# A change to a kernel

A Trainium2 kernel in raw Bass. Each change is traced through the code before it is run; then its result is given, and at the end why.

## The inputs

From the reference program:

~~~python
D_MODEL = 4096
BATCH = 1
SEQ = 256
DEPTH = 1
MIX_WIDTH = D_MODEL
BRANCH_WIDTH = MIX_WIDTH // 4
HEAD_DIM = 128
N_FOX_HEADS = BRANCH_WIDTH // HEAD_DIM
N_SB_HEADS = BRANCH_WIDTH // HEAD_DIM
SSM_GROUP = 16
N_SSM_GROUPS = BRANCH_WIDTH // SSM_GROUP
SSM_STATE = 64
LRU_BLOCKS = 16
LRU_BLOCK = BRANCH_WIDTH // LRU_BLOCKS
CONV_WIDTH = 4
LRU_C = 8.0
Q_BLOCK = 128
RMS_EPS = 1e-6
N_IN = 12 * BRANCH_WIDTH + N_FOX_HEADS
kernel_name = "hybrid_fox_sb_s5_rglru_parallel"
~~~

The reference program's inputs, by name, type and shape:

~~~text
x: float32 [1, 256, 4096]
g_pre: float32 [1, 4096]
w_in: float32 [1, 4096, 12296]
b_forget: float32 [1, 8]
ssm_a_re: float32 [1, 64, 64]
ssm_a_im: float32 [1, 64, 64]
ssm_log_dt: float32 [1, 64]
ssm_b_re: float32 [1, 64, 64, 16]
ssm_b_im: float32 [1, 64, 64, 16]
ssm_c_re: float32 [1, 64, 16, 64]
ssm_c_im: float32 [1, 64, 16, 64]
ssm_d: float32 [1, 1024]
w_glu: float32 [1, 1024, 1024]
b_glu: float32 [1, 1024]
conv_w: float32 [1, 4, 1024]
conv_b: float32 [1, 1024]
w_rgate: float32 [1, 16, 64, 64]
b_rgate: float32 [1, 1024]
w_igate: float32 [1, 16, 64, 64]
b_igate: float32 [1, 1024]
lru_lambda: float32 [1, 1024]
w_out: float32 [1, 4096, 4096]
g_post: float32 [1, 4096]
~~~

## The kernel

This version passes the check below. Parts that the changes do not touch are left out, as marked.

~~~python
import math
from contextlib import ExitStack
import concourse.bass as bass
from concourse import mybir
F32 = mybir.dt.float32
F32R = mybir.dt.float32r
BF16 = mybir.dt.bfloat16
ACT = mybir.ActivationFunctionType
ALU = mybir.AluOpType
AX = mybir.AxisListType
P = 128
D = 4096
T = 256
TT = T // P
NK = D // P
BW = D // 4
FT = BW // P
BLK = 512
JB = BLK // P
KC = 2
CH = NK // KC
CW = KC * BLK
RING = 4
LEAD = RING - 1
STATE, HG = 64, 16
SJ = 4
N_IN_BLOCKS = 24
N_OUT_BLOCKS = D // BLK
N_BLOCKS = N_IN_BLOCKS + N_OUT_BLOCKS
B_SRC, B_QK, B_V, B_G1, B_G2, B_OUT = 0, 4, 12, 16, 20, 24
EPS = 1e-6
QK_SCALE = float(P) ** -0.25
LRU_C = 8.0
ROUND = 1.5 * 2.0 ** 23
TWO_PI = 6.283185
PI_1 = 6.28125
PI_2 = 0.0019350051879882812
PI_3 = 2.0 * math.pi - 6.28125 - 0.0019350051879882812
NEG = -1.0e30
SSM0, LRU0, FOX0, SB0, KEY0 = 0, FT, 2 * FT, 3 * FT, 4 * FT
PC = {}
_at = 0
for _name, _n in (("g_pre", NK), ("a_re", 32), ("a_im", 32), ("log_dt", 32), ("b_forget", TT * FT),
                  ("ssm_d", FT), ("lam", FT), ("lru", FT * 9)):
    PC[_name] = (_at, _at + _n)
    _at += _n
NPAR = _at
TAP0, CONV_B, B_R, B_I, LOG_A, B_GLU = 0, 4, 5, 6, 7, 8
def hybrid_trunk(nc, x, par, bt, ct, wfg, wglu, wri, gpost, wall, out):
    ctx = ExitStack()
    with ctx:
        def sb(name, shape, dt=F32):
            return ctx.enter_context(nc.sbuf_tensor(name, shape, dt))
        def sem(name):
            return ctx.enter_context(nc.semaphore(name))
        acts = sb("acts", [P, NK, 2 * T], F32R)
        w_raw = sb("w_raw", [P, RING, CW])
        w_hi = sb("w_hi", [P, RING, CW], F32R)
        w_lo = sb("w_lo", [P, RING, CW], F32R)
        br = sb("br", [P, 6 * FT, T])
        vals = sb("vals", [P, TT, 2 * BW])
        cross = sb("cross", [P, JB, T])
        scr = sb("scr", [P, 5120])
        pars = sb("pars", [P, NPAR])
        small = sb("small", [P, 147])
        wf = sb("wf", [P, 2 * NK * FT + P], F32R)
        later = sb("later", [P, 2 * P])
        upto = sb("upto", [P, P])
        stacked = sb("stacked", [P, 32], BF16)
        head_sel = sb("head_sel", [P, 2], BF16)
        dec_rows = sb("dec_rows", [96, T], BF16)[:, :]
        ident = sb("ident", [P, P])
        ident_b = sb("ident_b", [P, P], BF16)
        causal_b = sb("causal_b", [P, P], BF16)
        strict_b = sb("strict_b", [P, P], BF16)
        main = ctx.enter_context(nc.psum_tensor("main", [P, 4, BLK], F32))
        side = ctx.enter_context(nc.psum_tensor("side", [P, 4, BLK], F32))
        x_rows = br[:, 0:32, :].rearrange("p (a k) t -> p a (k t)", a=TT)
        mixed = br[:, 0:32, :].rearrange("p (a k) t -> p a (k t)", a=TT)
        g_rows = br[:, 32:48, :].rearrange("p k t -> p (k t)")
        x_late = [vals[:, :, :].rearrange("p a n -> p (a n)"), scr[:, 0:D]]
        wf_raw = scr[:, 0:256].rearrange("p (k n) -> p k n", k=NK)
        wf_parts = wf[:, 0:2 * NK * FT].rearrange("p (k r n) -> p k r n", k=NK, r=2)
        fl_sel = small[0:2 * FT, 64:64 + FT]
        s5tmp = scr[:, 256:800].rearrange("p (n f) -> p n f", n=17)
        vflat = vals[:, :, :].rearrange("p a n -> p (a n)")
        s5_m1, s5_m2, s5_g = vflat[:, 0:512], vflat[:, 512:1024], vflat[:, 1024:1536]
        s5_h = [vflat[:, 1536:2048], vflat[:, 2048:2560], scr[:, 256:768], scr[:, 4400:4912]]
        s5_sin = [vflat[:, 2560:3072], vflat[:, 3072:3584]]
        s5_cos = [vflat[:, 3584:3840], vflat[:, 3840:4096]]
        rows = cross[:, :, :].rearrange("p j t -> p (j t)").rearrange("p (a n) -> p a n", a=TT)
        turned = main[:, 2:4, :].rearrange("p b (j t) -> p (b j) t", t=T)
        s5par = scr[:, D:D + FT * 5 * SJ].rearrange("p (f n) -> p f n", f=FT)
        ROWS = 96
        logf = scr[:, 4912:4912 + TT * ROWS].rearrange("p (a n) -> p a n", a=TT)
        dec_mid = scr[0:ROWS, 768:896].bitcast(BF16)
        dec_r1, dec_r2 = scr[0:ROWS, 2816:3072], scr[0:ROWS, 3072:3328]
        steps_t = scr[:, 3328:3328 + T]
        s5_bt = scr[:, 0:256].rearrange("p (r s) -> p r s", r=2)
        s5_ct = scr[:, 1024:1280].rearrange("p (j r h) -> p j r h", j=SJ, r=2)
        s5_cp = scr[:, 1280:1536].rearrange("p (j r h) -> p j r h", j=SJ, r=2)
        s5_u = scr[:, 1536:1792]
        s5_a, s5_k, s5_f, s5_q = (scr[:, 1792 + T * n:1792 + T * (n + 1)] for n in range(4))
        s5_c = [scr[:, 2816 + 128 * n:2816 + 128 * (n + 1)].rearrange("p (j h) -> p j h", j=SJ)
                for n in range(4)]
        glu_w = scr[:, 0:1024].rearrange("p (k n) -> p k n", k=FT)
        lru_w = scr[:, 1024:1280].rearrange("p (r n) -> p r n", r=2)
        lru_x, lru_xc = scr[:, 1280:1536], scr[:, 1536:1792]
        lru_ri = scr[:, 1792:2304]
        lru_a, lru_th, lru_s = scr[:, 2304:2560], scr[:, 2560:2816], scr[:, 2816:3072]
        glu_z = scr[:, 3072:5120].rearrange("p (n t) -> p n t", n=FT)
        at_q = scr[:, 0:256]
        at_v = scr[:, 256:512].rearrange("p (a d) -> p a d", a=TT)
        at_p, at_pt = scr[:, 896:1280], scr[:, 1280:1664]
        at_e, at_sp, at_r = scr[:, 1664:2048], scr[:, 2048:2432], scr[:, 2432:2816]
        sumsq, ms, rs_a, rs_b, rstd = (small[:, 4 * n:4 * n + 4] for n in range(5))
        rstd_qk = small[:, 18:20]
        s5_now = small[:, 20:40]
        lru_now = small[:, 40:49]
        ones = later[:, 0:1].to_broadcast([P, T])
        row_max, row_sum, row_inv = small[:, 54:56], small[:, 56:58], small[:, 58:60]
        ss_new, ss_all = small[:, 60:62], small[:, 62:64]
        fl_cross, fl_rows = scr[:, 3584:3840], scr[:, 3840:4096]
        fl_z, fl_e = (small[:, 112 + 16 * n:128 + 16 * n].rearrange("p (a n) -> p a n", a=TT)
                      for n in range(2))
        log_a = [scr[:, 4352 + 8 * n:4360 + 8 * n] for n in range(4)]
        def col(name, n=None):
            a, b = PC[name]
            return pars[:, a:b] if n is None else pars[:, a + n:a + n + 1]
        lru_par = col("lru").rearrange("p (f n) -> p f n", f=FT)
        halves = [(a, h) for a in range(TT) for h in range(2)]
        HW, QW = D // 2, D // 4
        pieces = [(a, q * QW, (q + 1) * QW) for a in range(TT) for q in range(4)]
        pieces[-1:] = [(TT - 1, 3 * QW, 3 * QW + BLK), (TT - 1, 3 * QW + BLK, D)]
        x_in = [sem(f"x_in{n}") for n in range(D // BLK)]
        par_in, wf_in = sem("par_in"), sem("wf_in")
        raw_in = [sem(f"raw_in{n}") for n in range(RING)]
        hi_ready, lo_ready = sem("hi_ready"), sem("lo_ready")
        w_used = sem("w_used")
        tm_done = sem("tm_done")
        bank_free = sem("bank_free")
        t_done, t_free = sem("t_done"), sem("t_free")
        squared, rms_act, rms_dve = sem("squared"), sem("rms_act"), sem("rms_dve")
        xt_done, u_hi, u_lo = sem("xt_done"), sem("u_hi"), sem("u_lo")
        consts, const_steps = sem("consts"), sem("const_steps")
        pa, pd = sem("pa"), sem("pd")
        wf_hi, wf_lo0, wf_lo = sem("wf_hi"), sem("wf_lo0"), sem("wf_lo")
        fl_mm, fl_act, fl_dve = sem("fl_mm"), sem("fl_act"), sem("fl_dve")
        bt_in, ct_in, p5_ready, su_ready = sem("bt_in"), sem("ct_in"), sem("p5_ready"), sem("su_ready")
        s5_ang, s5_frac, s5_trig, s5_cosd = sem("s5_ang"), sem("s5_frac"), sem("s5_trig"), sem("s5_cosd")
        s5_cq, s5_cprime = sem("s5_cq"), sem("s5_cprime")
        s5_bmm, s5_cmm, s5_dve, s5_done, side_free = (sem(n) for n in
                                                      ("s5_bmm", "s5_cmm", "s5_dve", "s5_done", "side_free"))
        gelu_done, wg_in, wr_in = sem("gelu_done"), sem("wg_in"), sem("wr_in")
        lru_v, lru_mm, lru_act, lru_done = sem("lru_v"), sem("lru_mm"), sem("lru_act"), sem("lru_done")
        glu_mm, glu_sig, glu_applied = sem("glu_mm"), sem("glu_sig"), sem("glu_applied")
# ... lines 157 to 167 left out
        N_CONST = 8
        FOX_AT, SB_AT = (4, 9), (0, 7)
        LRU_AT = (1, 8)
        C_AT = CH - 1
        TURN_AT, TRIG_AT = (CH - 2, 0, 3, 6), (0, 1, 4, 7)
        V_READ = B_G1 * TT
        IN_FREE = N_IN_BLOCKS * TT
        T_GATE = B_V
        T_AT = 1
        block = ctx.enter_context(nc.Block())
        @block.sync
        def _(sp):
            def load_x(n):
                for a in range(TT):
                    sp.dma_start(x_rows[:, a, n * BLK:(n + 1) * BLK],
                                 x[a * P:(a + 1) * P, n * BLK:(n + 1) * BLK]).then_inc(x_in[n], 16)
            def load(b, c):
                sp.dma_start(w_raw[:, c % RING, :],
                             wall[bass.ds(b, 1), :, c * CW:(c + 1) * CW].rearrange("b p n -> (b p) n")
                             ).then_inc(raw_in[c % RING], 16)
# ... lines 188 to 195 left out
            for c in range(CH):
                sp.wait_ge(lo_ready, c + 1)
                load((c + RING) // CH, (c + RING) % CH)
                if c + 4 < D // BLK:
                    load_x(c + 4)
            with sp.Fori(1, N_BLOCKS - 1) as b:
                for c in range(CH):
                    sp.wait_ge(lo_ready, b * CH + c + 1)
# ... lines 204 to 212 left out
        def _(pe):
# ... lines 214 to 231 left out
            def in_bank(b):
                def free(a):
                    if not isinstance(b, int) or b > 0:
                        pe.wait_ge(bank_free, b * TT + (a + 1 - TT))
                return free
            def chunk_in(b, c):
                chunk_tm(b, c, 0, in_bank(b))
            def turn_rows(b, n):
                pe.wait_ge(bank_free, b * TT + TT)
                if not isinstance(n, int) or n > 0:
                    pe.wait_ge(t_free, n)
                for j in range(JB):
                    for a in range(TT):
                        tr = pe.transpose(main[:, 2 + j // 2, (j % 2) * T + a * P:(j % 2) * T + (a + 1) * P],
                                          rows[:, a, j * P:(j + 1) * P], ident[:, :])
                tr.then_inc(t_done, 1)
            def turn(k):
                if k % JB == 0:
                    pe.wait_ge(x_in[k // JB], 16 * TT)
                if k >= 4:
                    pe.wait_ge(u_lo, k - 3)
                for a in range(TT):
                    tr = pe.transpose(side[:, k % 4, a * P:(a + 1) * P], x_rows[:, a, k * P:(k + 1) * P],
                                      ident[:, :])
                tr.then_inc(xt_done, 1)
            pe.wait_ge(consts, N_CONST)
            def warm(n):
                for _ in range(n):
                    pe.matmul(main[:, 3, 0:P], ident_b[:, :], ident_b[:, :], start=True, stop=True)
            warm(10)
            for k in range(4):
                turn(k)
            warm(30)
            for c in range(CH):
                for k in range(max(KC * c + 2, 4), min(KC * c + 4, NK)):
                    turn(k)
                pe.wait_ge(u_lo, KC * (c + 1))
                chunk_in(0, c)
            pe.wait_ge(wf_lo, 1)
            for k in range(NK):
                mm = pe.matmul(side[:, 3, :], wf[:, 2 * k * FT:2 * k * FT + P], acts[:, k, :], start=(k == 0),
                               stop=(k == NK - 1))
            mm.then_inc(fl_mm, 1)
            def src_block(i):
                def token_logits():
                    pe.wait_ge(fl_dve, 1)
                    for a in range(TT):
                        mm = pe.matmul(side[:, 2, a * FT:(a + 1) * FT], fl_rows[0:2 * FT, a * P:(a + 1) * P],
                                       fl_sel, start=True, stop=True)
                    mm.then_inc(fl_mm, 1)
                def forget_sums():
                    pe.wait_ge(lf_ready, 3)
                    pe.matmul(side[0:ROWS, 1, 0:P], logf[:, 0, :], upto[:, :], start=True, stop=True)
                    pe.matmul(side[0:ROWS, 1, P:T], logf[:, 0, :], later[:, 0:P], start=True, stop=False)
                    pe.matmul(side[0:ROWS, 1, P:T], logf[:, 1, :], upto[:, :], start=False,
                              stop=True).then_inc(dec_mm, 1)
                for c in range(CH):
                    if c == T_AT:
                        turn_rows(i - 1, i - 1)
                    if c == 3 and isinstance(i, int):
                        token_logits()
                    if c == 9 and isinstance(i, int):
                        forget_sums()
                    chunk_in(i, c)
            src_block(1)
            with pe.Fori(2, B_QK - B_SRC) as i:
                src_block(i)
            with pe.Fori(0, B_V - B_QK) as i:
                def s5_inputs():
                    pe.wait_ge(side_free, i + 1)
                    pe.wait_ge(su_ready, i + 1)
                    pe.wait_ge(bt_in, i * 64 + 64)
                    for r in range(2):
                        for j in range(SJ):
                            rows = slice(32 * j, 32 * j + 32)
                            mm = pe.matmul(side[:, j, r * T:(r + 1) * T], s5_bt[rows, r, :],
                                           s5_u[rows, :], start=True, stop=True)
                            if r == 1:
                                mm.then_inc(s5_bmm, 1)
                def s5_outputs():
                    pe.wait_ge(s5_cprime, i + 1)
                    pe.wait_ge(s5_done, i * SJ + SJ)
                    for r in range(2):
                        for j in range(SJ):
                            mm = pe.matmul(side[32 * j:32 * j + 32, 0, 0:T], s5_cp[:, j, r, :],
                                           s5_h[j][:, r * T:(r + 1) * T], start=(r == 0), stop=(r == 1))
                    mm.then_inc(s5_cmm, 1)
                for c in range(CH):
                    if c == 0:
                        s5_inputs()
                    if c == C_AT:
                        s5_outputs()
                    if c == T_AT:
                        turn_rows(i + (B_QK - 1), i + (B_QK - 1))
                    chunk_in(i + B_QK, c)
            def v_block(i):
                for c in range(CH):
                    if c == T_AT and isinstance(i, int):
                        turn_rows(B_V - 1, B_V - 1)
                    for a, at in enumerate(LRU_AT):
                        if c == at + 3:
                            pe.wait_ge(wr_in, i * 32 + 16 * (a + 1))
                            pe.wait_ge(lru_v, i * 18 + (9 * a + 6))
                            for r in range(2):
                                mm = pe.matmul(side[:, 0, r * T:(r + 1) * T], lru_w[:, r, :], lru_xc[:, :],
                                               start=True, stop=True)
                            mm.then_inc(lru_mm, 1)
                            pe.wait_ge(wg_in, i * 32 + 16 * (a + 1))
                            pe.wait_ge(gelu_done, 1)
                            for k in range(FT):
                                mm = pe.matmul(side[:, 1, 0:T], glu_w[:, k, :], br[:, SSM0 + k, :],
                                               start=(k == 0), stop=(k == FT - 1))
                            mm.then_inc(glu_mm, 1)
                    chunk_in(i + B_V, c)
            v_block(0)
            with pe.Fori(1, B_G1 - B_V) as i:
                v_block(i)
            def transposes(h):
                pe.transpose(side[:, 1, 0:P], at_p[:, 0:P], ident[:, :])
                pe.transpose(side[:, 1, P:2 * P], at_p[:, P:2 * P], ident[:, :])
                pe.transpose(side[:, 1, 2 * P:3 * P], at_p[:, 2 * P:3 * P], ident[:, :]).then_inc(at_tr, 1)
            def weighted_values(h):
                pe.wait_ge(at_ptd, h + 1)
                pe.wait_ge(vs_ready, h + 1)
                pe.matmul(side[:, 2, 0:T], at_v[:, 0, :], at_pt[:, 0:T], start=True, stop=False)
                pe.matmul(side[:, 2, P:T], at_v[:, 1, :], at_pt[:, T:3 * P], start=False,
                          stop=True).then_inc(at_out, 1)
            pe.wait_ge(t_free, T_GATE)
            def fox_block(i):
                for c in range(CH):
                    if c == T_AT and not isinstance(i, int):
                        turn_rows(i + (B_G1 - 1), i + (T_GATE - 1))
                    for a in range(2):
                        h = i * 2 + a
                        if c == FOX_AT[a]:
                            pe.wait_ge(qs_ready, h + 1)
                            pe.wait_ge(sel_ready, i + 1)
                            pe.wait_ge(dec_dve, 4)
                            select = head_sel[0:ROWS, a:a + 1].to_broadcast([ROWS, P])
                            key = br[:, KEY0 + h, :]
                            q0, q1 = side[:, 0, 0:P], side[:, 0, P:3 * P]
                            pe.matmul(q0, at_q[:, 0:P], key[:, 0:P], start=True, stop=False)
                            pe.matmul(q0, select, dec_rows[:, 0:P], start=False, stop=False)
                            pe.matmul(q0, ident_b[:, :], causal_b[:, :], start=False, stop=True)
                            pe.matmul(q1, at_q[:, P:T], key[:, :], start=True, stop=False)
                            pe.matmul(q1, select, dec_rows[:, :], start=False, stop=False)
                            pe.matmul(side[:, 0, 2 * P:3 * P], ident_b[:, :], causal_b[:, :],
                                      start=False, stop=True).then_inc(at_scores, 1)
                        if c == FOX_AT[a] + 4:
                            pe.wait_ge(at_norm, i * 4 + 2 * a + 2)
                            transposes(h)
                        if c == FOX_AT[a] + 5:
                            weighted_values(h)
                    chunk_in(i + B_G1, c)
            fox_block(0)
            with pe.Fori(1, B_G2 - B_G1) as i:
                fox_block(i)
            with pe.Fori(0, B_OUT - B_G2) as i:
                for c in range(CH):
                    for a in range(2):
                        h = i * 2 + (FT + a)
                        if c == SB_AT[a]:
                            pe.wait_ge(qs_ready, h + 1)
                            key = br[:, KEY0 + h, :]
                            q0, q1 = side[:, 0, 0:P], side[:, 0, P:3 * P]
                            pe.matmul(q0, at_q[:, 0:P], key[:, 0:P], start=True, stop=False)
                            pe.matmul(q0, ident_b[:, :], strict_b[:, :], start=False, stop=True)
                            pe.matmul(q1, at_q[:, P:T], key[:, :], start=True, stop=False)
                            pe.matmul(side[:, 0, 2 * P:3 * P], ident_b[:, :], strict_b[:, :],
                                      start=False, stop=True).then_inc(at_scores, 1)
                        if c == SB_AT[a] + 6:
                            pe.wait_ge(at_exp, i * 2 + (2 * FT + a + 1))
                            transposes(h)
                        if c == SB_AT[a] + 7:
                            weighted_values(h)
                    if c == T_AT:
                        turn_rows(i + (B_G2 - 1), i + (T_GATE + B_G2 - B_G1 - 1))
                    chunk_in(i + B_G2, c)
            def out_block(n, u):
                for c in range(CH):
                    if isinstance(n, int) and n == 0 and c == T_AT:
                        turn_rows(B_OUT - 1, T_GATE + B_OUT - B_G1 - 1)
                    chunk_tm(n + B_OUT, c, 2 * u,
                             in_bank(B_OUT) if isinstance(n, int) and n == 0 else
                             lambda a: pe.wait_ge(bank_free, n * TT + (IN_FREE - 2 * TT + a + 1)),
                             mixed_parts=isinstance(n, int) and n == 0)
            def last_block(n, u):
                for c in range(CH - RING):
                    chunk_tm(n + B_OUT, c, 2 * u,
                             lambda a: pe.wait_ge(bank_free, n * TT + (IN_FREE - 2 * TT + a + 1)))
                for a in range(TT):
                    for c in range(CH - RING, CH):
                        pe.wait_ge(lo_ready, (n + B_OUT) * CH + c + 1)
                        for kk in range(KC):
                            k, s = KC * c + kk, c % RING
                            u_h, u_l = acts[:, k, a * P:(a + 1) * P], acts[:, k, T + a * P:T + (a + 1) * P]
                            wh, wl = w_hi[:, s, kk * BLK:(kk + 1) * BLK], w_lo[:, s, kk * BLK:(kk + 1) * BLK]
                            pe.matmul(main[:, 2 * u + a, :], u_h, wh, start=False, stop=False)
                            pe.matmul(main[:, 2 * u + a, :], u_h, wl, start=False, stop=False)
                            mm = pe.matmul(main[:, 2 * u + a, :], u_l, wh, start=False, stop=(k == NK - 1))
                    mm.then_inc(tm_done, 1)
            out_block(0, 0)
            pe.wait_ge(t_free, T_GATE + B_OUT - B_G1)
            with pe.Fori(0, (N_OUT_BLOCKS - 2) // 2) as ii:
                out_block(ii * 2 + 1, 1)
                out_block(ii * 2 + 2, 0)
            last_block(N_OUT_BLOCKS - 1, 1)
        @block.scalar
        def _(act):
            def high(b, c):
                act.wait_ge(raw_in[c % RING], b * (16 * CH // RING) + 16 * (c // RING + 1))
                if not (isinstance(b, int) and b * CH + c < RING):
                    act.wait_ge(w_used, b * CH + (c - RING + 1))
                act.activation(w_hi[:, c % RING, :], w_raw[:, c % RING, :], ACT.Copy).then_inc(hi_ready, 1)
            def take_rows(b, place, func, scale):
                for a in range(TT):
                    if a < TT - 1:
                        act.wait_ge(tm_done, b * (TT - 1) + a + 1)
                    else:
                        act.wait_ge(w_used, b * CH + CH)
                    act.activation(place(a), main[:, a, :], func, scale=scale[:, a:a + 1]).then_inc(bank_free, 1)
            def take_turned(n):
                act.wait_ge(t_done, n + 1)
                act.activation(br[:, bass.ds(n * JB, JB), :], turned, ACT.Copy).then_inc(t_free, 1)
            in_rows = lambda a: rows[:, a, :]
            act.dma_start(pars[:, :], par).then_inc(par_in, 16)
            act.wait_ge(consts, 2)
            act.activation(small[:, 145:146], small[:, 144:145], ACT.Copy)
            def square_half(a, h):
                for n in range(h * JB, (h + 1) * JB):
                    act.wait_ge(x_in[n], 16 * TT)
                if (a, h) != (0, 0):
                    act.wait_ge(squared, 2 * a + h)
                act.activation(scr[:, 1024:1024 + HW], x_rows[:, a, h * HW:(h + 1) * HW], ACT.Square,
                               accum_out=sumsq[:, 2 * a + h:2 * a + h + 1]).then_inc(squared, 1)
            def take_high(k):
                act.wait_ge(xt_done, k + 1)
                act.activation(acts[:, k, 0:T], side[:, k % 4, 0:T], ACT.Copy,
                               scale=col("g_pre", k)).then_inc(u_hi, 1)
            tmp = lambda n: s5tmp[:, n, :]
# ... lines 472 to 477 left out
            for c in range(CH):
# ... lines 479 to 486 left out
                if c == 3:
                    act.wait_ge(wf_in, 16)
                    act.activation(wf_parts[:, :, 0, :], wf_raw, ACT.Copy).then_inc(wf_hi, 1)
                if 4 <= c < 12 and c % 2:
                    square_half((c - 5) // 4, (c - 5) // 2 % 2)
                if c == 12:
                    act.wait_ge(rms_dve, 2)
                    act.activation(rs_a[:, 0:TT], ms[:, 0:TT], ACT.Sqrt).then_inc(rms_act, 1)
                if c == 6:
                    act.wait_ge(pd, 9)
                    act.activation(tmp(4), tmp(1), ACT.Exp).then_inc(pa, 1)
                    act.activation(tmp(5), tmp(1), ACT.Tanh, scale=0.5).then_inc(pa, 1)
                if c == 8:
                    act.activation(tmp(6), tmp(3), ACT.Sin, scale=TWO_PI).then_inc(pa, 1)
                    act.activation(tmp(7), tmp(3), ACT.Sin, scale=TWO_PI / 2).then_inc(pa, 1)
                if c == CH - 1:
                    act.wait_ge(rms_dve, 8)
                    take_rows(0, in_rows, ACT.Copy, rstd)
            act.wait_ge(fl_mm, 1)
            act.activation(fl_cross[0:2 * FT, :], side[0:2 * FT, 3, T:2 * T], ACT.Copy).then_inc(fl_act, 1)
            def load_inputs(f):
                for j in range(SJ):
                    rows = slice(32 * j, 32 * j + 32)
                    act.dma_start(s5_bt[rows, :, :], bt[bass.ds(f, 1), rows, j * 2 * P:(j + 1) * 2 * P]
                                  .rearrange("f p (r s) -> (f p) r s", r=2)).then_inc(bt_in, 16)
            def turns(f, j):
                act.wait_ge(p5_ready, f + 1)
                turn = s5_now[:, j:j + 1]
                act.activation(s5_a, steps_t, ACT.Copy, scale=turn).then_inc(s5_ang, 1)
                act.activation(s5_k, steps_t, ACT.Copy, scale=turn, bias=ROUND).then_inc(s5_ang, 1)
                act.wait_ge(s5_ang, f * (3 * SJ) + 3 * j + 2)
                act.activation(s5_k, s5_k, ACT.Copy, bias=-ROUND).then_inc(s5_ang, 1)
            act.wait_ge(wf_lo, 1)
            load_inputs(0)
            def src_block(i):
                for c in range(CH):
                    high(i, c + LEAD)
                    if c == T_AT + 1:
                        take_turned(i - 1)
                    if c == 5 and isinstance(i, int):
                        act.wait_ge(fl_dve, 3)
                        act.activation(fl_e, fl_z, ACT.Abs).then_inc(fl_act, 1)
                        act.wait_ge(fl_act, 2)
                        act.activation(fl_e, fl_e, ACT.Exp, scale=-1.0).then_inc(fl_act, 1)
                        act.wait_ge(fl_act, 3)
                        act.activation(fl_e, fl_e, ACT.Ln, bias=1.0).then_inc(fl_act, 1)
                    if c == 10 and isinstance(i, int):
                        act.wait_ge(dec_mm, 1)
                        act.activation(dec_rows, side[0:ROWS, 1, 0:T], ACT.Copy, scale=-1.0).then_inc(dec_neg, 1)
                    if c == CH - 1:
                        take_rows(i, in_rows, ACT.Copy, rstd)
            src_block(1)
            with act.Fori(2, B_QK - B_SRC) as i:
                src_block(i)
            turns(0, 0)
            def s5_block(i):
                def tables(j):
                    act.wait_ge(s5_frac, i * SJ + j + 1)
                    if j >= 2:
                        act.wait_ge(s5_done, i * SJ + j - 1)
                    act.activation(s5_sin[j % 2][:, 0:T], s5_f, ACT.Sin, scale=-TWO_PI).then_inc(s5_trig, 1)
                    act.activation(s5_sin[j % 2][:, T:2 * T], s5_f, ACT.Sin, scale=TWO_PI).then_inc(s5_trig, 1)
                    act.activation(s5_q, s5_f, ACT.Sin, scale=TWO_PI / 2).then_inc(s5_trig, 1)
                    act.wait_ge(s5_trig, i * 4 * SJ + 4 * j + 3)
                    act.activation(s5_q, s5_q, ACT.Square, scale=math.sqrt(2.0)).then_inc(s5_trig, 1)
                    act.wait_ge(s5_trig, i * 4 * SJ + 4 * j + 4)
                    act.activation(s5_cos[j % 2], s5_q, ACT.Identity, scale=-1.0, bias=1.0).then_inc(s5_cosd, 1)
                for c in range(CH):
                    if c == TRIG_AT[0]:
                        tables(0)
                    high(i + B_QK, c + LEAD)
                    if c == 0:
                        act.dma_start(s5_ct, ct[bass.ds(i, 1), :, :].rearrange("f p n -> (f p) n")
                                      .rearrange("p (j r h) -> p j r h", j=SJ, r=2)).then_inc(ct_in, 16)
                    if c in TRIG_AT[1:]:
                        tables(TRIG_AT.index(c))
                    if c in TURN_AT[1:]:
                        turns(i, TURN_AT.index(c))
                    if c == TURN_AT[0] and not isinstance(i, int):
                        turns(i + 1, 0)
                    if c == 5 and not isinstance(i, int):
                        act.wait_ge(s5_bmm, i * SJ + SJ)
                        load_inputs(i + 1)
                    if c == T_AT + 1:
                        take_turned(i + (B_QK - 1))
                    if c == CH - 1:
                        take_rows(i + B_QK, in_rows, ACT.Copy, rstd_qk)
            with act.Fori(0, B_V - B_QK - 1) as i:
                s5_block(i)
            s5_block(B_V - B_QK - 1)
            act.wait_ge(side_free, FT + 1)
            act.activation(br[:, SSM0:SSM0 + FT, :], br[:, SSM0:SSM0 + FT, :],
                           ACT.Gelu_apprx_tanh).then_inc(gelu_done, 1)
            def v_block(i):
                for c in range(CH):
                    high(i + B_V, c + LEAD)
                    if c == T_AT + 1 and isinstance(i, int):
                        take_turned(B_V - 1)
                    for a, at in enumerate(LRU_AT):
                        f = i * 2 + a
                        if c == at:
                            act.dma_start(glu_w, wglu[bass.ds(f, 1), :, :].rearrange("f p n -> (f p) n")
                                          .rearrange("p (k n) -> p k n", k=FT)).then_inc(wg_in, 16)
                            act.dma_start(lru_w, wri[bass.ds(f, 1), :, :].rearrange("f p n -> (f p) n")
                                          .rearrange("p (r n) -> p r n", r=2)).then_inc(wr_in, 16)
                        if c == at + 3:
                            act.wait_ge(lru_mm, f + 1)
                            act.activation(lru_ri[:, 0:T], side[:, 0, 0:T], ACT.Sigmoid,
                                           bias=lru_now[:, B_R:B_R + 1]).then_inc(lru_act, 1)
                            act.activation(lru_ri[:, T:2 * T], side[:, 0, T:2 * T], ACT.Sigmoid,
                                           bias=lru_now[:, B_I:B_I + 1]).then_inc(lru_act, 1)
                            act.wait_ge(lru_act, i * 12 + 6 * a + 1)
                            act.activation(lru_a, lru_ri[:, 0:T], ACT.Exp,
                                           scale=lru_now[:, LOG_A:LOG_A + 1]).then_inc(lru_act, 1)
                            act.activation(lru_th, lru_ri[:, 0:T], ACT.Tanh,
                                           scale=lru_now[:, LOG_A:LOG_A + 1]).then_inc(lru_act, 1)
                            act.wait_ge(lru_act, i * 12 + 6 * a + 3)
                            act.activation(lru_s, lru_a, ACT.Square).then_inc(lru_act, 1)
                        if c == at + 5:
                            act.wait_ge(lru_v, i * 18 + 9 * a + 7)
                            act.activation(lru_s, lru_s, ACT.Sqrt, scale=-1.0).then_inc(lru_act, 1)
                            act.wait_ge(glu_mm, f + 1)
                            act.wait_ge(par_in, 16)
                            act.activation(glu_z[:, f, :], side[:, 1, 0:T], ACT.Sigmoid,
                                           bias=lru_now[:, B_GLU:B_GLU + 1]).then_inc(glu_sig, 1)
                    if c == CH - 1:
                        take_rows(i + B_V, lambda a: vals[:, a, bass.ds(i * BLK, BLK)], ACT.Copy, rstd)
            v_block(0)
            with act.Fori(1, B_G1 - B_V) as i:
                v_block(i)
            def copy_weights(h):
                act.wait_ge(at_tr, h + 1)
                act.activation(at_pt, side[:, 1, 0:3 * P], ACT.Copy).then_inc(at_ptd, 1)
            def take_gate(b):
                act.wait_ge(t_done, b - (B_G1 - T_GATE))
                take_rows(b, in_rows, ACT.Silu, rstd)
            def fox_block(i):
                for c in range(CH):
                    high(i + B_G1, c + LEAD)
                    for a in range(2):
                        h = i * 2 + a
                        if c == FOX_AT[a] + 1:
                            act.wait_ge(at_max, h + 1)
                            act.activation(at_p[:, 0:P], side[:, 0, 0:P], ACT.Exp, bias=row_max[:, 0:1],
                                           accum_out=row_sum[:, 0:1]).then_inc(at_exp, 1)
                            act.activation(at_p[:, P:3 * P], side[:, 0, P:3 * P], ACT.Exp, bias=row_max[:, 1:2],
                                           accum_out=row_sum[:, 1:2]).then_inc(at_exp, 1)
                        if c == FOX_AT[a] + 4:
                            copy_weights(h)
                    if c == CH - 2:
                        act.activation(small[:, 146:147], later[:, 0:1], ACT.Silu)
                    if c == CH - 1:
                        take_gate(i + B_G1)
            fox_block(0)
            with act.Fori(1, B_G2 - B_G1) as i:
                fox_block(i)
            def mix_high(c):
                for k in range(KC * c, KC * (c + 1)):
                    act.wait_ge(t_free, T_GATE + k // JB + 1)
                    act.activation(acts[:, k, 0:T], br[:, k, :], ACT.Copy).then_inc(mix_hi, 1)
            def sb_block(i):
                for c in range(CH):
                    high(i + B_G2, c + LEAD)
                    if isinstance(i, int) and 0 < c < CH - 1:
                        act.wait_ge(w_used, (B_OUT - 1) * CH + c)
                        mix_high(c - 1)
                    for a in range(2):
                        h = i * 2 + (FT + a)
                        if c == SB_AT[a] + 1:
                            act.wait_ge(at_scores, h + 1)
                            act.activation(at_e, side[:, 0, 0:3 * P], ACT.Abs).then_inc(sb_act, 1)
                            act.wait_ge(sb_act, i * 6 + 3 * a + 1)
                            act.activation(at_e, at_e, ACT.Exp, scale=-1.0).then_inc(sb_act, 1)
                            act.wait_ge(sb_act, i * 6 + 3 * a + 2)
                            act.activation(at_e, at_e, ACT.Ln, bias=1.0).then_inc(sb_act, 1)
                        if c == SB_AT[a] + 3:
                            act.wait_ge(sb_dve, i * 8 + 4 * a + 4)
                            act.activation(at_p, at_e, ACT.Exp).then_inc(at_exp, 1)
                        if c == SB_AT[a] + 6:
                            copy_weights(h)
                    if c == CH - 2:
                        act.activation(small[:, 146:147], later[:, 0:1], ACT.Silu)
                    if c == CH - 1:
                        take_gate(i + B_G2)
            with act.Fori(0, B_OUT - B_G2 - 1) as i:
                sb_block(i)
            sb_block(B_OUT - B_G2 - 1)
            def squares(n, u):
                for a in range(TT):
                    if a < TT - 1:
                        act.wait_ge(tm_done, n * (TT - 1) + N_IN_BLOCKS * (TT - 1) + a + 1)
                    else:
                        act.wait_ge(w_used, (n + B_OUT) * CH + CH)
                    if not (isinstance(n, int) and n == 0):
                        act.wait_ge(o_ss, n)
                    act.activation(side[:, a, :], main[:, 2 * u + a, :], ACT.Square,
                                   accum_out=ss_new[:, a:a + 1]).then_inc(o_sq, 1)
            def late_load(n, c):
                at = slice(c % FT * BLK, (c % FT + 1) * BLK)
                if n == 0 and c < FT:
                    act.wait_ge(at_o, 2 * FT)
                    act.dma_start(g_rows[:, at], gpost[at].partition_broadcast(P)).then_inc(g_in, 16)
                elif n == 0 or c < FT:
                    a = 0 if n == 0 else 1
                    act.wait_ge(at_o, 2 * FT)
                    act.dma_start(x_late[a][:, at], x[a * P:(a + 1) * P, at]).then_inc(xl_in[a], 16)
# ... lines 693 to 704 left out
            out_block(0, 0)
            with act.Fori(0, (N_OUT_BLOCKS - 2) // 2) as ii:
                out_block(ii * 2 + 1, 1)
                out_block(ii * 2 + 2, 0)
# ... lines 709 to 717 left out
        def _(dve):
            def low(b, c):
                dve.wait_ge(hi_ready, b * CH + c + 1)
                if not (isinstance(b, int) and b * CH + c < RING):
                    dve.wait_ge(w_used, b * CH + (c - RING + 1))
                dve.tensor_tensor(w_lo[:, c % RING, :], w_raw[:, c % RING, :],
                                  w_hi[:, c % RING, :].bitcast(F32), ALU.subtract).then_inc(lo_ready, 1)
# ... lines 725 to 729 left out
            def stepped(instruction):
                nonlocal n_pd
                instruction.then_inc(pd, 1)
                n_pd += 1
                return n_pd
# ... lines 735 to 802 left out
            def lru_decays():
                e, s, s2, q = log_a
                for n in range(7, 1, -2):
                    dve.wait_ge(pd, n_pd)
                    stepped(dve.scalar_tensor_tensor(q, q, 1.0 / n, s2, ALU.add, ALU.mult))
                dve.wait_ge(pd, n_pd)
                y = stepped(dve.scalar_tensor_tensor(q, q, 1.0, s, ALU.add, ALU.mult))
                y = stepped(dve.tensor_scalar(e, col("lam"), 0.0, LRU_C, ALU.min, ALU.mult))
                dve.wait_ge(pd, y)
                y = stepped(dve.scalar_tensor_tensor(lru_par[:, :, LOG_A:LOG_A + 1].rearrange("p f n -> p (f n)"),
                                                     q, -2.0 * LRU_C, e, ALU.mult, ALU.add))
# ... lines 814 to 825 left out
            def norm_sums():
                dve.wait_ge(squared, 2 * TT)
                sq = sumsq.rearrange("p (a h) -> p h a", h=2)
                dve.tensor_tensor(ms[:, 0:TT], sq[:, 0, :], sq[:, 1, :], ALU.add).then_inc(rms_dve, 1)
                dve.wait_ge(rms_dve, 1)
                dve.tensor_scalar(ms[:, 0:TT], ms[:, 0:TT], 1.0 / D, EPS, ALU.mult, ALU.add).then_inc(rms_dve, 1)
            def norm_root():
                dve.wait_ge(rms_act, 1)
                root(rms_dve, 2, slice(0, TT))
                dve.tensor_scalar(rstd_qk, rstd[:, 0:TT], QK_SCALE, None, ALU.mult).then_inc(rms_dve, 1)
            def take_low(k):
                dve.wait_ge(u_hi, k + 1)
                dve.scalar_tensor_tensor(acts[:, k, T:2 * T], side[:, k % 4, 0:T], col("g_pre", k),
                                         acts[:, k, 0:T].bitcast(F32), ALU.mult, ALU.subtract).then_inc(u_lo, 1)
# ... lines 840 to 876 left out
            def take_s5(f):
                dve.tensor_scalar(s5_now, s5par[:, f, :], 1.0, None, ALU.mult).then_inc(p5_ready, 1)
            def take_source(f):
                dve.tensor_scalar(s5_u, br[:, SSM0 + f, :], 1.0, None, ALU.mult).then_inc(su_ready, 1)
            dve.wait_ge(pd, n_pd)
            take_s5(0)
            def forget_values():
                dve.wait_ge(fl_mm, 2)
                for a in range(TT):
                    dve.scalar_tensor_tensor(fl_z[:, a, :], side[:, 2, a * FT:(a + 1) * FT], rstd[:, a:a + 1],
                                             col("b_forget")[:, a * FT:(a + 1) * FT], ALU.mult,
                                             ALU.add).then_inc(fl_dve, 1)
                dve.memset(logf, 0.0).then_inc(fl_dve, 1)
            def log_forgets():
                dve.wait_ge(fl_act, 4)
                dve.wait_ge(fl_dve, 4)
                for n in range(3):
                    dve.scalar_tensor_tensor(logf[:, :, 32 * n:32 * n + FT], fl_z, 0.0, fl_e, ALU.min,
                                             ALU.subtract).then_inc(lf_ready, 1)
            def decay_rows():
                dve.wait_ge(dec_neg, 1)
                dve.scalar_tensor_tensor(dec_r1, side[0:ROWS, 1, 0:T], -1.0, dec_rows, ALU.mult,
                                         ALU.subtract).then_inc(dec_dve, 1)
                dve.wait_ge(dec_dve, 1)
                dve.tensor_scalar(dec_mid, dec_r1, 1.0, None, ALU.mult).then_inc(dec_dve, 1)
                dve.wait_ge(dec_dve, 2)
                dve.tensor_tensor(dec_r2, dec_r1, dec_mid, ALU.subtract).then_inc(dec_dve, 1)
                dve.tensor_scalar(dec_rows[32:64, :], dec_mid[32:64, :], 1.0, None, ALU.mult).then_inc(dec_dve, 1)
                dve.wait_ge(dec_dve, 3)
                dve.tensor_scalar(dec_rows[64:96, :], dec_r2[64:96, :], 1.0, None, ALU.mult).then_inc(side_free, 1)
            def src_block(i):
                for c in range(CH):
                    low(i, c + LEAD)
                    if c == 4 and isinstance(i, int):
                        forget_values()
                    if c == 7 and isinstance(i, int):
                        log_forgets()
                    if c == 11 and isinstance(i, int):
                        decay_rows()
            src_block(1)
            with dve.Fori(2, B_QK - B_SRC) as i:
                src_block(i)
            dve.wait_ge(t_free, FT // JB)
# ... lines 920 to 922 left out
            def s5_block(i):
                for c in range(CH):
# ... lines 925 to 960 left out
                    if c == C_AT:
                        dve.wait_ge(s5_cmm, i + 1)
                        y = br[:, SSM0 + i, :]
                        dve.scalar_tensor_tensor(y, y, pars[:, bass.ds(i + PC["ssm_d"][0], 1)], side[:, 0, 0:T],
                                                 ALU.mult, ALU.add).then_inc(side_free, 1)
            with dve.Fori(0, B_V - B_QK - 1) as i:
                s5_block(i)
            s5_block(B_V - B_QK - 1)
            dve.wait_ge(t_free, B_QK)
            with dve.Fori(0, B_G1 - B_V) as i:
                for c in range(CH):
                    low(i + B_V, c + LEAD)
                    for a, at in enumerate(LRU_AT):
                        f, done = i * 2 + a, i * 18 + 9 * a
                        now = lambda n: lru_now[:, n:n + 1]
                        if c == at:
                            dve.wait_ge(lo_ready, (i + B_V) * CH + (at + LEAD + 1))
                            dve.tensor_scalar(lru_now, lru_par[:, f, :], 1.0, None, ALU.mult).then_inc(lru_v, 1)
                            dve.tensor_scalar(lru_x, br[:, LRU0 + f, :], 1.0, None, ALU.mult).then_inc(lru_v, 1)
                            dve.wait_ge(lru_v, done + 2)
                            dve.tensor_scalar(lru_xc, lru_x, now(TAP0 + 3), now(CONV_B), ALU.mult,
# ... lines 982 to 990 left out
                        if c == at + 6:
# ... lines 992 to 995 left out
                            dve.wait_ge(lru_v, done + 9)
                            dve.tensor_tensor_scan(br[:, LRU0 + f, :], lru_a, lru_x, 0.0, ALU.mult,
                                                   ALU.add).then_inc(lru_done, 1)
            dve.wait_ge(glu_sig, FT)
            dve.tensor_tensor(br[:, SSM0:SSM0 + FT, :], br[:, SSM0:SSM0 + FT, :], glu_z,
                              ALU.mult).then_inc(glu_applied, 1)
            def apply_gate(g):
                dve.wait_ge(t_done, g + (T_GATE + 1))
                tiles = br[:, bass.ds(g * JB, JB), :]
                dve.tensor_tensor(tiles, tiles, turned, ALU.mult).then_inc(t_free, 1)
            def head_out(h):
                dve.wait_ge(at_out, h + 1)
                dve.tensor_scalar(br[:, FOX0 + h, :], side[:, 2, 0:T], 1.0, None, ALU.mult).then_inc(at_o, 1)
            def fox_block(i):
                for c in range(CH):
# ... lines 1011 to 1016 left out
                    for a in range(2):
                        h = i * 2 + a
                        if c == FOX_AT[a] + 1:
                            dve.wait_ge(at_scores, h + 1)
                            dve.tensor_reduce(row_max[:, 0:1], side[:, 0, 0:P], AX.X, ALU.max, negate=True)
                            dve.tensor_reduce(row_max[:, 1:2], side[:, 0, P:3 * P], AX.X, ALU.max,
                                              negate=True).then_inc(at_max, 1)
                        if c == FOX_AT[a] + 2:
                            dve.wait_ge(at_exp, i * 4 + 2 * a + 2)
# ... lines 1026 to 1033 left out
            fox_block(0)
            with dve.Fori(1, B_G2 - B_G1) as i:
                fox_block(i)
            def mix_low(c):
                for k in range(KC * c, KC * (c + 1)):
                    dve.wait_ge(mix_hi, k + 1)
                    dve.tensor_tensor(acts[:, k, T:2 * T], br[:, k, :], acts[:, k, 0:T].bitcast(F32),
                                      ALU.subtract).then_inc(mix_lo, 1)
            def sb_block(i):
                for c in range(CH):
# ... lines 1044 to 1048 left out
                    for a in range(2):
# ... lines 1050 to 1063 left out
                        if c == SB_AT[a] + 8:
                            head_out(h)
            with dve.Fori(0, B_OUT - B_G2 - 1) as i:
                sb_block(i)
            sb_block(B_OUT - B_G2 - 1)
            def weigh(n, u):
                for a in range(TT):
                    dve.wait_ge(o_sq, n * TT + a + 1)
                    dve.wait_ge(g_in, 16 * FT)
                    dve.tensor_tensor(mixed[:, a, bass.ds(n * BLK, BLK)], main[:, 2 * u + a, :],
                                      g_rows[:, bass.ds(n * BLK, BLK)], ALU.mult).then_inc(bank_free, 1)
                if not (isinstance(n, int) and n == 0):
                    dve.wait_ge(o_ss, n)
                    dve.tensor_tensor(ss_all, ss_all, ss_new, ALU.add).then_inc(o_ss, 1)
                else:
                    dve.tensor_copy(ss_all, ss_new).then_inc(o_ss, 1)
            def out_block(n, u):
                for c in range(CH):
                    if not (isinstance(n, int) and n == N_OUT_BLOCKS - 1 and c + LEAD >= CH):
                        low(n + B_OUT, c + LEAD)
                    if isinstance(n, int) and n == 0 and c == T_AT + 1:
                        apply_gate(B_OUT - B_G1 - 1)
                    if isinstance(n, int) and n == 0 and c in (3, 4):
                        mix_low(c - 3 + CH - 2)
                    if c == CH - 1 and not (isinstance(n, int) and n == N_OUT_BLOCKS - 1):
                        weigh(n, u)
            out_block(0, 0)
            with dve.Fori(0, (N_OUT_BLOCKS - 2) // 2) as ii:
                out_block(ii * 2 + 1, 1)
                out_block(ii * 2 + 2, 0)
            out_block(N_OUT_BLOCKS - 1, 1)
            def mean_square(a):
                n, one = N_OUT_BLOCKS - 1, slice(a, a + 1)
                dve.wait_ge(o_sq, n * TT + a + 1)
                dve.wait_ge(o_ss, n + a)
                dve.tensor_tensor(ss_all[:, one], ss_all[:, one], ss_new[:, one], ALU.add).then_inc(o_ss, 1)
                dve.wait_ge(o_ss, n + a + 1)
                dve.tensor_scalar(ms[:, one], ss_all[:, one], 1.0 / D, EPS, ALU.mult, ALU.add).then_inc(fin_dve, 1)
            def last_root(a):
                dve.wait_ge(fin_act, a + 1)
                dve.wait_ge(fin_dve, 6 * a + 1)
                root(fin_dve, 6 * a + 1, slice(a, a + 1))
                dve.wait_ge(xl_in[a], 16 * FT)
            def last_weigh(a):
                n = N_OUT_BLOCKS - 1
                dve.tensor_tensor(mixed[:, a, n * BLK:(n + 1) * BLK], main[:, 2 + a, :],
                                  g_rows[:, n * BLK:(n + 1) * BLK], ALU.mult).then_inc(bank_free, 1)
                dve.wait_ge(bank_free, IN_FREE + n * TT + a + 1)
            def finish(part):
                a, lo, hi = part
                dve.scalar_tensor_tensor(mixed[:, a, lo:hi], mixed[:, a, lo:hi], rstd[:, a:a + 1],
                                         x_late[a][:, lo:hi], ALU.mult, ALU.add).then_inc(fin_sum, 1)
# ... lines 1116 to 1130 left out
        def _(pool):
            pool.iota(steps_t, pattern=[[1, T]], base=0, channel_multiplier=0,
                      allow_small_or_imprecise_dtypes=True).then_inc(consts, 1)
            pool.memset(small[:, 144:145], ROUND).then_inc(consts, 1)
            pool.memset(later[:, :], 1.0).then_inc(const_steps, 1)
# ... lines 1136 to 1141 left out
            def choose(t, op, fill, sign):
                pool.affine_select(out=t, in_=t, compare_op=op, fill=fill, base=0,
                                   pattern=[[-sign, P]], channel_multiplier=sign).then_inc(consts, 1)
# ... lines 1145 to 1150 left out
            pool.wait_ge(consts, N_CONST)
            with pool.Fori(0, B_V - B_QK) as i:
                def fraction(j):
                    g = i * SJ + j
                    pool.wait_ge(s5_ang, g * 3 + 3)
                    if j:
                        pool.wait_ge(s5_trig, g * 4)
                    pool.tensor_tensor(s5_f, s5_k, s5_a, ALU.subtract).then_inc(s5_frac, 1)
                def output_factors():
                    now = lambda n: s5_now[:, n * SJ:(n + 1) * SJ].unsqueeze(2).to_broadcast([P, SJ, 2 * HG])
                    pool.wait_ge(ct_in, i * 16 + 16)
                    pool.wait_ge(s5_bmm, i * SJ + SJ)
                    c_re, c_im = s5_ct[:, :, 0, :], s5_ct[:, :, 1, :]
                    for n, (part, factor) in enumerate(((c_re, 2), (c_im, 4), (c_re, 4), (c_im, 3))):
                        pool.tensor_tensor(s5_c[n], part, now(factor), ALU.mult).then_inc(s5_cq, 1)
                    pool.wait_ge(s5_cq, i * 5 + 4)
                    pool.tensor_tensor(s5_cp[:, :, 0, :], s5_c[0], s5_c[1], ALU.add).then_inc(s5_cq, 1)
                    pool.wait_ge(s5_cq, i * 5 + 5)
                    pool.tensor_tensor(s5_cp[:, :, 1, :], s5_c[2], s5_c[3], ALU.add).then_inc(s5_cprime, 1)
# ... lines 1170 to 1172 left out
            def fetch_queries(h):
                pool.wait_ge(glu_applied, 1)
                pool.wait_ge(t_free, T_GATE)
                pool.tensor_copy(at_q, br[:, FOX0 + h, :]).then_inc(qs_ready, 1)
            def fetch_values(h):
                pool.wait_ge(bank_free, V_READ)
                pool.tensor_copy(at_v, vals[:, :, bass.ds(h * P, P)]).then_inc(vs_ready, 1)
            with pool.Fori(0, B_G2 - B_G1) as i:
                for a in range(2):
                    h = i * 2 + a
# ... lines 1183 to 1189 left out
                    fetch_values(h)
            with pool.Fori(0, B_OUT - B_G2) as i:
                for a in range(2):
                    h = i * 2 + (FT + a)
# ... lines 1194 to 1197 left out
def _lay_out(v):
    import numpy as np
    f32 = np.float32
    sizes = [BW] * 4 + [FT] + [BW] * 8
# ... lines 1202 to 1218 left out
    def put(name, a):
        par[:, PC[name][0]:PC[name][1]] = a
# ... lines 1221 to 1224 left out
    put("b_forget", np.broadcast_to(np.tile(v["b_forget"][0], TT), (P, TT * FT)))
# ... lines 1226 to 1254 left out
def kernel(**inputs):
    import numpy as np
    import concourse.bacc as bacc
    from concourse.bass_utils import run_bass_kernel_spmd
    arrays = _lay_out({n: np.asarray(a) for n, a in inputs.items()})
    nc = bacc.Bacc("TRN2", target_bir_lowering=False, num_devices=1)
    args = [nc.dram_tensor(f"in_{n}", a.shape, mybir.dt.from_np(a.dtype), kind="ExternalInput").ap()
            for n, a in arrays.items()]
    out = nc.dram_tensor("out_0", (T, D), F32, kind="ExternalOutput").ap()
    hybrid_trunk(nc, *args, out)
    r = run_bass_kernel_spmd(nc, [{f"in_{n}": a for n, a in arrays.items()}], core_ids=[0])
    return r.results[0]["out_0"].reshape(1, T, D)
~~~

## The check

Each version is built for the chip and then run in the instruction-level simulator with its race detector on. The run must end, and the outputs must be finite and agree with the reference within bounds. A version can fail by a data race, a semaphore race, a deadlock, NaN or inf, wrong values, a read of memory that it has not written, or a refusal by the build. The simulator fills memory that was never written with NaN and refuses most reads of bytes that still belong to an earlier tile.

## Change 1, to the kernel above

~~~diff
--- before.py
+++ after.py
@@ -60,6 +60,8 @@
         br = sb("br", [P, 6 * FT, T])
         vals = sb("vals", [P, TT, 2 * BW])
         cross = sb("cross", [P, JB, T])
+        with nc.sbuf_tensor("y_parts", [P, 5120], F32R) as y_parts:
+            pass
         scr = sb("scr", [P, 5120])
         pars = sb("pars", [P, NPAR])
         small = sb("small", [P, 147])
@@ -343,6 +345,8 @@
                                                start=(k == 0), stop=(k == FT - 1))
                             mm.then_inc(glu_mm, 1)
                     chunk_in(i + B_V, c)
+            pe.wait_ge(gelu_done, 2)
+            pe.matmul(side[:, 3, 0:256], y_parts[:, 3072:3200], y_parts[:, 3200:3456], start=True, stop=True)
             v_block(0)
             with pe.Fori(1, B_G1 - B_V) as i:
                 v_block(i)
@@ -577,6 +581,7 @@
             act.wait_ge(side_free, FT + 1)
             act.activation(br[:, SSM0:SSM0 + FT, :], br[:, SSM0:SSM0 + FT, :],
                            ACT.Gelu_apprx_tanh).then_inc(gelu_done, 1)
+            act.activation(y_parts[:, 3072:3072+512], br[:, SSM0:SSM0 + 2, :], ACT.Copy).then_inc(gelu_done, 1)
             def v_block(i):
                 for c in range(CH):
                     high(i + B_V, c + LEAD)
~~~

### Trace

1. The hunks.
 - Hunk 1 allocates `y_parts` [P, 5120] F32R and closes its `with` at once, just before `scr` [P, 5120].
 - Hunk 2, on PE ahead of `v_block(0)`: a wait for `gelu_done` 2 and a matmul into `side[:, 3, 0:256]` from `y_parts` columns 3072:3456.
 - Hunk 3, on ScalarE after the Gelu: a Copy from `br[:, SSM0:SSM0 + 2, :]` to `y_parts[:, 3072:3584]`, incrementing `gelu_done` a second time.

2. Space. `y_parts` is released before `scr` is entered, and both take 5120 × 4 = 20480 bytes per partition. If a released range is handed out again, `scr` lies on the same bytes, and the peak does not grow. The name `y_parts` then means `scr` columns, with 3072:3584 in use. No sum is needed.

3. Which `scr` users own 3072:3584? They are `dec_r2` (3072:3328), `steps_t` (3328:3584), `s5_c[2]` and `s5_c[3]` (3072:3328), and `glu_z[:, 0:2]` later. Is any still being read when the Copy writes? ScalarE first does `act.wait_ge(side_free, FT + 1)`, which is 9. `decay_rows` gives 1 and eight S5 blocks give 8, so 9 means the last S5 block's output was taken. That followed `s5_cmm`, which followed `s5_cprime` 8 (last reads of `s5_c`) and `s5_done` 32 (after the tables built from `steps_t`). The old readers have finished.

4. Does a later `glu_z` write collide with PE's read of `y_parts`? The first write, for f = 0, comes at c = 6 after `act.wait_ge(glu_mm, f + 1)`. `glu_mm` is raised by a PE matmul issued after the new one, and the Trainium skill states that matmuls start and complete in program order. The old read is therefore over, and the same chain orders the two ScalarE writes through `gelu_done` 2.

5. PSUM bank 3 of `side`. `s5_inputs` wrote banks 0 to 3; the DVE work on them ends before `s5_done` 32, which PE awaited in the last `s5_outputs`. The V blocks use banks 0 and 1, attention 0 to 2, `squares` 0 and 1. The output of 256 fp32 is 1024 bytes, inside one 2 KiB bank; `start=True` clears only that bank's bits. Nothing printed reads it afterwards. Operands are both F32R, 128 and 256 columns, inside the 512 columns written.

6. Can the new PE wait hang? The Gelu needs `side_free` 9, raised by DVE after PE's `s5_outputs` of block 7, all issued before the new wait. ScalarE's preceding `take_rows` needs `w_used` for block 11, also already issued by PE. The wait is reachable. The older `pe.wait_ge(gelu_done, 1)` inside `v_block` is then met trivially, with both increments from ScalarE.

7. The Copy's shapes: the output is [P, 512], the input [P, 2, 256]; 512 elements each. Whether the builder insists on equal shapes is not shown, so no refusal can rest on this.

8. What orders the Copy after the Gelu? The Gelu writes `br[:, SSM0:SSM0 + FT, :]`, eight tiles of 256 columns, and raises `gelu_done` to 1. The very next ScalarE instruction reads tiles 0 and 1 of that output. Between them stands no `act.wait_ge(gelu_done, 1)`. Does the engine's queue close this? The queue fixes issue order, but the Trainium page on Bass-level hazards in VectorE reports same-engine reads after writes coming back stale without a semaphore, a ScalarE accumulator output among them, and says the compiler treats such a pair as needing one. ScalarE code elsewhere pays for the order: `act.wait_ge(lru_act, i * 12 + 6 * a + 1)` precedes the Exp of `lru_ri`, and `act.wait_ge(fl_act, 2)` precedes the Exp of `fl_e`. The Copy's own increment comes too late to help, and PE's wait for 2 orders PE only.

9. Correction to step 8: the source cited there is the Trainium skill's VectorE page, "VectorE: DVE Perf Modes". The finding stands: an unordered write and read of `br` tiles 0 and 1.

10. Weighing. Slots, banks, semaphores and the `glu_z` reuse close. The read after write on `br` occurs on every schedule, as adjacent instructions on one queue with no wait. The matmul's result is unused, so output values should hold; the race detector is expected to report the Gelu and Copy first.

Verdict before the run: it fails with a data race (chance of passing: 10 in 100).

### Result

The version failed with a data race.

~~~text
RaceCondition: Single-core race (core 0)
READ(br) without proper synchronization with prior op WRITE(br) which is Activation instruction #580, but this READ is only synchronized with Activation instructions through #577.
Prior Instruction I-4623 : ACT Activation wait:S[side_free]>=9 out=[dt.float32@br_set:[[12288, 128], [1, 2048]]] in=[dt.float32@br_set:[[12288, 128], [1, 2048]], 0, 1, 0] func=ActivationFunctionType.Gelu_apprx_tanh  update:S[gelu_done]++1
Current Instruction I-4624 : ACT Activation out=[dt.float32r@y_parts_set+3072:[[5120, 128], [1, 512]]] in=[dt.float32@br_set:[[12288, 128], [1, 512]], 0, 1, 0] func=ActivationFunctionType.Copy  update:S[gelu_done]++1
~~~

## Trying a fix

Step 8 found this. I-4623 is the Gelu writing br and raising gelu_done to 1; I-4624 is the Copy reading 512 elements of br. It is ordered only through Activation #577, short of #580. A wait for gelu_done 1 before the Copy supplies the missing order.

~~~diff
--- before.py
+++ after.py
@@ -582,4 +582,5 @@
             act.activation(br[:, SSM0:SSM0 + FT, :], br[:, SSM0:SSM0 + FT, :],
                            ACT.Gelu_apprx_tanh).then_inc(gelu_done, 1)
+            act.wait_ge(gelu_done, 1)
             act.activation(y_parts[:, 3072:3072+512], br[:, SSM0:SSM0 + 2, :], ACT.Copy).then_inc(gelu_done, 1)
             def v_block(i):
~~~

The Gelu alone can bring gelu_done to 1, since the Copy's increment follows the new wait, so both the read of br and the second increment are ordered. The Gelu does not depend on the new PE matmul, so no cycle forms. What remains is a hidden fault on the bytes shared with scr: steps_t, s5_c and glu_z. The chains through side_free 9 and glu_mm appear to cover them, and side bank 3 has no later reader. Chance of passing: 90 in 100.

The patched version passed the check.

The pass confirms that the wait orders the Gelu's write before the Copy's read, and that no second fault lay behind it for the checker; the patched version was not run on a chip. The patch cures the fault and keeps every part of the change. The lines that raise `s5_done` are left out, so the part of the ordering for the `scr` bytes and bank 3 that runs through it rests on the pass, not on the printed code.

## Why change 1 failed

The rule is that in raw Bass a read of what the same engine just wrote often needs a wait on the writer's increment. It comes from the check and from the Trainium skill's VectorE page, which says AWS's compiler treats such a pair as needing a semaphore. Its measured stale reads are for VectorE pairs and for a ScalarE accumulator output used as the next op's `scale` operand. A ScalarE tile read like this one is not measured there, so harm on a chip is unclear (not run). Stale columns would reach only the added matmul, whose result no printed line reads.

Before the change no ScalarE instruction read the Gelu's output right behind it; PE's matmuls did, after their own `pe.wait_ge(gelu_done, 1)`.

The trace in hindsight. The forecast was right, and step 8 decided it. One step contains false words, and one list is short. Step 8 places the stale-read report in "the Trainium page on Bass-level hazards in VectorE"; the report stands in the VectorE page on DVE perf modes, as step 9 corrected. Step 3's list of the users of `scr` 3072:3584 omits `x_late[1]`, which is `scr[:, 0:D]`; it is loaded only after `act.wait_ge(at_o, 2 * FT)`, so the step's conclusion holds. The counts stand: `side_free` 1 + 8 = 9, 512 elements on each side, 1024 bytes in the bank. The patched version's pass settles, for the checker, the doubts over `scr` aliasing, bank 3, the PE wait and the shape question step 7 left open.

To carry over. When an added instruction reads what an earlier instruction of the same engine writes, look for an explicit drain of that engine between the two, or a wait on that engine, before the read, that shows the writer has completed, such as one on the writer's increment; a wait that only another engine performs does not order the pair.
